# A change to a kernel

A Trainium2 kernel in Tile. Each change is traced through the code before it is run; then its result is given, and at the end why.

## The inputs

From the reference program:

~~~python
D_MODEL = 1024
BATCH = 1
SEQ = 512
DEPTH = 2
DEC_BATCH = 8
DEC_SEQ = 4
PAST_LEN = 1024
PAGE_SIZE = 128
N_A_LAYERS = DEPTH // 2
N_B_LAYERS = DEPTH - N_A_LAYERS
SSM_INNER = 2 * D_MODEL
SSM_HEAD_DIM = 64
SSM_HEADS = SSM_INNER // SSM_HEAD_DIM
SSM_GROUPS = 4
SSM_HEADS_PER_GROUP = SSM_HEADS // SSM_GROUPS
SSM_STATE = 128
CONV_WIDTH = 4
CONV_DIM = SSM_INNER + 2 * SSM_GROUPS * SSM_STATE
SSM_CHUNK = 128
SSM_IN_DIM = SSM_INNER + CONV_DIM + SSM_HEADS
ATT_HEAD_DIM = 128
KV_HEADS = D_MODEL // ATT_HEAD_DIM
WINDOWS = (128, 512, 2048)
DILATIONS = (1, 4, 16)
N_DIL_GROUPS = len(WINDOWS)
Q_HEADS = N_DIL_GROUPS * KV_HEADS
Q_WIDTH = Q_HEADS * ATT_HEAD_DIM
ATT_WIDTH = KV_HEADS * ATT_HEAD_DIM
B_IN_DIM = Q_WIDTH + ATT_WIDTH
WINDOW_MAX = max(WINDOWS)
N_BUCKETS = 32
MAX_DISTANCE = WINDOW_MAX
NORM_EPS = 1e-5
NEG_INF = -1e30
kernel_name = "yoco_ssd_dilated_window_step"
_drawn_inputs = setup_inputs
def setup_inputs(seed: int = 0) -> dict:
    key = jax.random.key(seed)
    ks = jax.random.split(key, 24)
    nrm = jax.random.normal
    f32 = jnp.float32
    n_old = min(WINDOW_MAX, PAST_LEN)
    dt0 = jnp.exp(jax.random.uniform(ks[0], (N_A_LAYERS, SSM_HEADS), f32)
                  * (math.log(0.1) - math.log(0.001)) + math.log(0.001))
    return {
        "x_prompt": nrm(ks[1], (BATCH, SEQ, D_MODEL), f32),
        "x_sample": nrm(ks[2], (DEC_BATCH, DEC_SEQ, D_MODEL), f32),
        "state_ssm": 0.5 * nrm(ks[3], (N_A_LAYERS, DEC_BATCH, SSM_HEADS, SSM_HEAD_DIM, SSM_STATE), f32),
        "state_conv": nrm(ks[4], (N_A_LAYERS, DEC_BATCH, CONV_WIDTH - 1, CONV_DIM), f32),
        "cache_kv": nrm(ks[5], (DEC_BATCH, n_old, 2, KV_HEADS, ATT_HEAD_DIM), f32),
        "a_norm": 1.0 + 0.02 * nrm(ks[6], (N_A_LAYERS, D_MODEL), f32),
        "a_w_in": nrm(ks[7], (N_A_LAYERS, D_MODEL, SSM_IN_DIM), f32) * D_MODEL ** -0.5,
        "a_conv_w": nrm(ks[8], (N_A_LAYERS, CONV_WIDTH, CONV_DIM), f32) * CONV_WIDTH ** -0.5,
        "a_conv_b": 0.02 * nrm(ks[9], (N_A_LAYERS, CONV_DIM), f32),
        "a_dt_bias": dt0 + jnp.log(-jnp.expm1(-dt0)),
        "a_A_log": jnp.log(jax.random.uniform(ks[10], (N_A_LAYERS, SSM_HEADS), f32, 1.0, 16.0)),
        "a_D": 1.0 + 0.02 * nrm(ks[11], (N_A_LAYERS, SSM_HEADS), f32),
        "a_gate_norm": 1.0 + 0.02 * nrm(ks[12], (N_A_LAYERS, SSM_INNER), f32),
        "a_w_out": nrm(ks[13], (N_A_LAYERS, SSM_INNER, D_MODEL), f32) * SSM_INNER ** -0.5,
        "rel_bias": 0.5 * nrm(ks[14], (N_BUCKETS, Q_HEADS), f32),
        "kv_norm": 1.0 + 0.02 * nrm(ks[15], (D_MODEL,), f32),
        "w_kv": nrm(ks[16], (D_MODEL, 2 * ATT_WIDTH), f32) * D_MODEL ** -0.5,
        "b_norm": 1.0 + 0.02 * nrm(ks[17], (N_B_LAYERS, D_MODEL), f32),
        "b_w_in": nrm(ks[18], (N_B_LAYERS, D_MODEL, B_IN_DIM), f32) * D_MODEL ** -0.5,
        "b_w_out": nrm(ks[19], (N_B_LAYERS, ATT_WIDTH, D_MODEL), f32) * ATT_WIDTH ** -0.5,
        "final_norm": 1.0 + 0.02 * nrm(ks[20], (D_MODEL,), f32),
    }
def setup_inputs(seed=0):
    import zlib
    import numpy as np
    out = dict(_drawn_inputs(seed))
    spreads = {}
    factors = {'a_D': 5.432, 'a_gate_norm': 4.046, 'kv_norm': 2.857, 'b_norm': 8.0, 'final_norm': 2.95}
    for name, (base, spread) in spreads.items():
        noise = np.random.default_rng([zlib.crc32(name.encode()), seed]).standard_normal(out[name].shape)
        drawn = base * np.exp(spread * noise) if base else spread * noise
        out[name] = __import__('jax').numpy.asarray(drawn.astype(out[name].dtype))
    for name, factor in factors.items():
        out[name] = (out[name] * factor).astype(out[name].dtype)
    return out
~~~

## The kernel

This version passes the check below. Parts that the changes do not touch are left out, as marked.

~~~python
import math
from contextlib import ExitStack
import numpy as np
import concourse.bacc as bacc
import concourse.bass as bass
import concourse.tile as tile
from concourse import mybir
from concourse._compat import with_exitstack
from concourse.masks import make_identity
F32 = mybir.dt.float32
F32R = mybir.dt.float32r
AF = mybir.ActivationFunctionType
ALU = mybir.AluOpType
AX = mybir.AxisListType
D = 1024
SEQ = 512
NB = 8
TS = 4
T = SEQ + NB * TS
HA = 256
HB = T - HA
KD = D // 128
# ... lines 23 to 27 left out
CONV = 3072
NCT = CONV // 128
ATH = 8
PAST = 1024
NU = 640
SK = NU + TS
V0N = 32 * 63
V1N = 160
VN = V0N + 2 * V1N
# ... lines 37 to 51 stand in the diff
    nf = np.maximum(n, 1).astype(np.float32)
    large = 16 + (np.log(nf / np.float32(16.0)) / np.float32(math.log(2048 / 16)) * np.float32(16.0)).astype(np.int32)
    return np.where(n < 16, n, np.minimum(large, 31))
def _one_hot(dist, valid):
    oh = np.zeros((33, dist.size), np.float32)
    d = np.where(valid, dist, 0).reshape(-1)
    v = valid.reshape(-1)
    col = np.arange(d.size)
    oh[_bucket(d)[v], col[v]] = 1.0
# ... lines 61 to 65 left out
def _bias_one_hots():
    r = np.arange(4)[:, None, None, None]
    pb = np.arange(2)[None, :, None, None]
    rk = np.arange(4)[None, None, :, None]
    x = np.arange(63)[None, None, None, :]
    d0 = 4 * (31 - x) + (r - rk) + 128 * (1 - pb)
# ... lines 72 to 79 left out
    for dil, nw in ((1, 128), (4, 128), (16, 128)):
        for t in range(TS):
            dd = PAST + t - pos
            smp.append(_one_hot(dd, (dd >= 0) & (dd % dil == 0) & (dd // dil <= nw)))
    return np.concatenate(parts, 1), np.stack(smp, 1)
def _consts():
# ... lines 86 to 98 left out
    for c, lo in ((0, (row >= 8) & (row < 12)), (2, (row >= 4) & (row < 8)), (4, np.arange(128) >= 33)):
        hl[:, c] = lo
        hl[:, c + 1] = 1 - 2 * lo
# ... lines 102 to 104 left out
def tile_yoco_step(
    ctx: ExitStack,
    tc: tile.TileContext,
    xT, w_in, w_dt, w_out, wkv, wb, wo, gains, convp, dconst, dskip, sconv, s0, ck, cv,
    rel, ohp, ohs, cst, seg,
    yT, kvT, convT, ssmP, ssmS,
):
    nc = tc.nc
    dma = nc.sync.dma_start
# ... lines 114 to 117 left out
    hold = tc.keep_in_program_order
    def mm(*a, **k):
        pin(nc.tensor.matmul(*a, **k))
    def transpose(*a):
        pin(nc.tensor.transpose(*a))
    const = ctx.enter_context(tc.tile_pool(name="const", bufs=1))
    slab = ctx.enter_context(tc.tile_pool(name="slab", bufs=SLAB))
    wpool = ctx.enter_context(tc.tile_pool(name="wpool", bufs=2))
    psum = ctx.enter_context(tc.tile_pool(name="psum", bufs=1, space=bass.MemoryType.PSUM))
    dram = ctx.enter_context(tc.tile_pool(name="dram", bufs=1, space=bass.MemoryType.DRAM))
    def half(name, dt=F32, shape=(128, 4, T)):
        return slab.tile(list(shape), dt, name=name, tag="s")
    def pj(name, cols=512):
        return psum.tile([128, cols], F32, name=name, tag="pj", bufs=3)
    def pss(name, shape=(128, 512)):
        return psum.tile(list(shape), F32, name=name, tag="ss", bufs=5)
    def f32(ap):
# ... lines 135 to 143 stand in the diff
    ones = const.tile([128, 128], F32, name="ones")
    nc.vector.memset(ones, 1.0)
    inv = const.tile([128, 2], F32, name="inv")
    nc.vector.memset(inv[:, 0:1], 1.0 / D)
    nc.vector.memset(inv[:, 1:2], 0.25 / INNER)
    inv_d, inv_i = inv[:, 0:1], inv[:, 1:2]
    epst = const.tile([128, 1], F32, name="epst")
    nc.vector.memset(epst, EPS)
    warm = const.tile([128, 1], F32, name="warm")
    nc.scalar.activation(warm, epst, AF.Sqrt)
    csts = const.tile([128, 166], F32, name="csts")
    nc.gpsimd.dma_start(csts, cst)
    tri, smask, sel, hls = csts[:, 0:128], csts[:, 128:144], csts[:, 144:160], csts[:, 160:166]
    def fetch_w(src):
        raw = wpool.tile([128, 8, 128], F32, name="wraw", bufs=3)
        dma(raw, src)
        return raw
    def split_w(raw, both=None, lo_eng=nc.vector, fixed=False):
        if both is None:
            hi = wpool.tile([128, 8, 128], F32R, name="whi", bufs=2)
            lo = wpool.tile([128, 8, 128], F32R, name="wlo", bufs=2)
        else:
            hi, lo = both[:, 0], both[:, 1]
        a = nc.scalar.activation(hi, raw, AF.Copy)
        b = lo_eng.tensor_tensor(lo, raw, f32(hi), op=ALU.subtract)
        if fixed:
            hold(a)
            hold(b)
        return hi, lo
    def load_w(src, both=None, lo_eng=nc.vector):
        raw = fetch_w(src)
        with tc.high_priority():
            return split_w(raw, both, lo_eng)
    def hi_lo_rows(out, src, c, rows=128):
        nc.scalar.activation(out, src, AF.Copy, scale=hls[0:rows, c + 1:c + 2])
        nc.vector.scalar_tensor_tensor(out, src, hls[0:rows, c:c + 1], f32(out), op0=ALU.mult, op1=ALU.add)
# ... lines 180 to 182 left out
    def proj_steps(p, ws, act_h, act_l, c0, c1, k0=0, k1=None):
        n = len(ws) * 8
        o = p[:, 0:c1 - c0]
        for k in range(k0, n if k1 is None else k1):
            hi, lo = ws[k // 8]
            ah, al = act_h[k // 4][:, k % 4, c0:c1], act_l[k // 4][:, k % 4, c0:c1]
            mm(o, hi[:, k % 8, :], ah, start=k == 0, stop=False)
            yield
            mm(o, hi[:, k % 8, :], al, start=False, stop=False)
            yield
            mm(o, lo[:, k % 8, :], ah, start=False, stop=k == n - 1)
            yield
    def full(*a, **k):
        for _ in proj_steps(*a, **k):
            pass
    BLK = (0, 128, 256, 384, T - 128)
    def ms_add(ms, sq, inv, first, last):
        for b, c0 in enumerate(BLK):
            mm(ms[:, b:b + 1], sq[:, c0:c0 + 128], inv, start=first and b == 0, stop=last, skip_group_check=True)
    def rstd_of(ms):
        sd = const.tile([128, 5], F32, name="sd", bufs=2)
        nc.scalar.activation(sd, ms[:, 0:5], AF.Sqrt, bias=epst)
        nc.vector.reciprocal(sd, sd)
        dgl = half("dg", shape=(128, 4, 136))
# ... lines 207 to 211 left out
        ra, rb = pss("ra"), pss("rb")
        mm(ra.rearrange("p (a b) -> p a b", a=4), ones, dg, start=True, stop=True)
        mm(rb[:, 0:32].rearrange("p (a b) -> p a b", a=4), ones, dl, start=True, stop=True)
        rs = const.tile([128, T], F32, name="rstd", tag="rstd", bufs=2)
        nc.scalar.copy(rs[:, 0:SEQ], ra)
        nc.vector.tensor_copy(rs[:, SEQ:T], rb[:, 0:32])
        return rs
    def rstd_fin(ms, n, b0s, dg, scale=1.0, later=False, keep=lambda ins: ins):
        nb = len(b0s)
        sd = const.tile([128, 5], F32, name="sd", bufs=2)
        keep(nc.scalar.activation(sd[:, 0:nb], ms[:, 0:nb], AF.Sqrt, bias=epst, scale=scale))
        keep(nc.vector.reciprocal(sd[:, 0:nb], sd[:, 0:nb]))
        for b, b0 in enumerate(b0s):
            w = min(128, n - 128 * b)
            keep(nc.vector.tensor_scalar(dg[:, 128 * b:128 * b + w], ident[:, 128 - w:128], sd[:, b:b + 1], None,
                                         op0=ALU.mult))
        def spread():
            rp = pss("rp")
            mm(rp[:, 0:n], ones, dg[:, 0:n], start=True, stop=True)
            return rp
        return spread if later else spread()
    h1d = dram.tile([128, KD, T], F32, name="h1d")
# ... lines 234 to 240 left out
    vnd = dram.tile([NB, TS, ATH, 128], F32, name="vnd")
    def dap(t, off, ap):
        a = t[:]
        return bass.AP(tensor=a.tensor, offset=a.offset + off, ap=ap)
    actx = ExitStack()
    wk = actx.enter_context(tc.tile_pool(name="wk_a", bufs=2))
    ac = actx.enter_context(tc.tile_pool(name="ac", bufs=1))
    def tt(name, cols=T):
        return wk.tile([128, cols], F32, name=name, tag="t", bufs=4)
# ... lines 250 to 258 stand in the diff
    dma(dcs, dconst)
    tm = half("tm").rearrange("p a b -> p (a b)")
    segm = tm[:, 0:136]
    dma(segm, seg)
    cvp = ac.tile([128, NCT, 5], F32, name="cvp")
    dma(cvp, convp)
    scv = ac.tile([128, NCT, NB, 3], F32, name="scv")
    dma(scv, sconv)
    dsk = ac.tile([128, 16], F32, name="dsk")
    dma(dsk, dskip)
    cvo = ac.tile([128, NCT, 27], F32, name="cvo")
    sqx = [half("sqx0"), half("sqx1")]
    def x_square(i, c0, c1):
        hold(nc.scalar.activation(sqx[i][:, :, c0:c1], x_t[i][:, :, c0:c1], AF.Square))
    def x_sum(i, c0, c1):
        sq = sqx[i][:, :, c0:c1]
        hold(nc.vector.tensor_tensor(sq[:, 0:2], sq[:, 0:2], sq[:, 2:4], op=ALU.add))
        hold(nc.vector.tensor_tensor(sq[:, 0], sq[:, 0], sq[:, 1], op=ALU.add))
    def x_means(ms, i, c0, c1, one=False):
        n = c1 - c0
        b0s = [min(128 * b, n - 128) for b in range((n + 127) // 128)]
        for b, b0 in enumerate(b0s):
# ... lines 281 to 341 stand in the diff
    dec = ac.tile([128, 12, NH], F32, name="dec")
    nega = ac.tile([128, 1], F32, name="nega")
    dp = [None]
    def dt_proj():
        dp[0] = pss("dp")
        for k in range(KD):
            for j in range(4):
                xk = x_t[k // 4][:, k % 4, :]
                o = dp[0][32 * j:32 * j + 32]
                mm(o[:, 0:128], wd[:, k, :], xk[:, 128 * j:128 * j + 128], start=k == 0, stop=False, skip_group_check=True)
                mm(o[:, 128:136], wd[:, k, :], xk[:, SEQ + 8 * j:SEQ + 8 * j + 8], start=False, stop=k == KD - 1,
                   skip_group_check=True)
    def dt_chain():
        nc.vector.tensor_scalar(t0, dp[0][:, 0:136], dcs[:, 0:1], None, op0=ALU.add)
        nc.vector.scalar_tensor_tensor(t1, t0, -1.0, t0, op0=ALU.mult, op1=ALU.min)
        nc.scalar.activation(t2, t1, AF.Exp)
        tc.keep_in_program_order(nc.scalar.activation(nega, dcs[:, 1:2], AF.Exp))
        nc.vector.tensor_scalar(t3, t2, 1.0, None, op0=ALU.add)
        nc.scalar.activation(t1, t3, AF.Ln)
        nc.vector.tensor_scalar(t3, t3, -1.0, 1e-30, op0=ALU.add, op1=ALU.max)
        nc.vector.reciprocal(t3, t3)
        nc.vector.tensor_tensor(t1, t1, t2, op=ALU.mult)
        nc.vector.tensor_tensor(t1, t1, t3, op=ALU.mult)
        nc.vector.tensor_scalar(t3, t2, -0.5, 1.0, op0=ALU.mult, op1=ALU.add)
        nc.vector.tensor_tensor(t3, t3, t2, op=ALU.mult)
        nc.vector.tensor_tensor(t1, t1, t3, op=ALU.max)
        nc.vector.scalar_tensor_tensor(t0, t0, 0.0, t1, op0=ALU.max, op1=ALU.add)
        nc.vector.tensor_scalar(t1, t0, nega, -1.0, op0=ALU.mult, op1=ALU.mult)
        nc.vector.tensor_tensor_scan(t2, segm, t1, 0.0, op0=ALU.mult, op1=ALU.add)
        nc.scalar.activation(t3, t2, AF.Exp)
        for c0, n, w in ((0, 1, 128), (128, 2, TS)):
            v = t2[:, c0:c0 + n * w].rearrange("p (n w) -> p n w", w=w)
            o = t4[:, c0:c0 + n * w].rearrange("p (n w) -> p n w", w=w)
            nc.vector.tensor_tensor(o, v[:, :, w - 1:w].to_broadcast([128, n, w]), v, op=ALU.subtract)
        nc.scalar.activation(t4, t4, AF.Exp)
        nc.vector.tensor_tensor(t4, t4, t0, op=ALU.mult)
        dma(acd, t2[:, 0:128])
        dma(ecd, t3[:, 0:128])
        for j in range(4):
            rows = slice(32 * j, 32 * j + 32)
            dma(asd[:, 8 * j:8 * j + 8], t2[rows, 128:136])
            dma(esd[:, 8 * j:8 * j + 8], t3[rows, 128:136])
            dma(dap(eld, (4 + 2 * j) * NH, [[1, NH], [NH, 2]]), t3[rows, 131:136:4])
        dma(dap(eld, 0, [[1, 128], [1, 1]]), t3[:, 127:128])
        dma(dec, dap(eld, 0, [[0, 128], [1, 12 * NH]]))
        nc.gpsimd.memset(pads, 0.0)
        for i, s in enumerate((t2, t0, t4)):
            for r in range(2):
                thrice(pads[:, i, 64 * r:64 * r + 64].rearrange("p (b c) -> p b c", c=32), s[:, 128:136])
    def tok_transposes():
        tp = pss("tp", (128, 4, 128))
        for i, s in enumerate((t2, t0, t4)):
            transpose(tp[:, i, :], s[:, 0:128], ident)
        nc.scalar.copy(tok[:, 0:4].rearrange("p c i h -> p i c h"), tp[:, 0:3].rearrange("p i (c h) -> p i c h", h=NH))
        yield
        tq = pss("tq", (128, 4, 128))
        for i in range(3):
            transpose(tq[:, i, :], pads[:, i, :], ident)
        for r in range(2):
            rows = slice(64 * r, 64 * r + 64)
            tv = tq[rows, 0:3].rearrange("p i (q r h) -> p i q r h", r=2, h=NH)[:, :, :, r, :]
# ... lines 403 to 415 stand in the diff
        o = tt("co", n)
        nc.scalar.activation(o, cb[:, 0:n], AF.Identity, scale=cvp[:, ti, 0:1], bias=cvp[:, ti, 4:5])
        for k in range(1, 4):
            nc.vector.scalar_tensor_tensor(o, cb[:, k:k + n], cvp[:, ti, k:k + 1], o, op0=ALU.mult, op1=ALU.add)
        th = cb[:, 0:n]
        nc.scalar.activation(th, o, AF.Tanh)
        nc.vector.scalar_tensor_tensor(out[:, 0:SEQ], th[:, 0:SEQ], 1.0, o[:, 0:SEQ], op0=ALU.add, op1=ALU.mult)
        nc.vector.scalar_tensor_tensor(out[:, SEQ:T].rearrange("p (b c) -> p b c", c=TS), samp(th), 1.0, samp(o),
                                       op0=ALU.add, op1=ALU.mult)
    def samp(a):
        v = a[:, SEQ + 3:SEQ + 4]
        return bass.AP(tensor=v.tensor, offset=v.offset, ap=[v.ap[0], [7, NB], [1, TS]])
    def bc(ap, n):
        return ap[:, :, None].to_broadcast([ap.shape[0], ap.shape[1], n])
    BT, CT = half("BT"), half("CT")
    v_t = [None] * 4
# ... lines 432 to 438 stand in the diff
            xs_t[ti // 4] = half("xs")
        return xs_t[ti // 4][:, ti % 4, :]
    def conv_tile(ti, w):
# ... lines 442 to 448 stand in the diff
            uz_t[g] = half("uz")
        th = tt("zth")
# ... lines 451 to 459 stand in the diff
    def gate_skip(g):
        v, xs = v_t[g], xs_t[g]
        for i in range(4):
            vi = v[:, i, :]
            nc.vector.scalar_tensor_tensor(vi, xs[:, i, :], dsk[:, 4 * g + i:4 * g + i + 1], vi, op0=ALU.mult, op1=ALU.add)
        v_done.add(g)
        for i in range(z_done.get(g, 0)):
            gate_mul_a(g, i)
    def gate_mul_a(g, i):
        vi, uz = v_t[g][:, i, :], uz_t[g][:, i, :]
        last = g == 3
        (nc.vector if last else nc.gpsimd).tensor_tensor(vi, vi, uz, op=ALU.mult)
# ... lines 472 to 474 left out
        sq = tt("sq")
        nc.scalar.activation(sq, vi, AF.Square)
        if last and i == 3:
            sq_last.append(sq)
        else:
            nc.gpsimd.tensor_tensor(ssq, ssq, sq, op=ALU.add)
    sq_last = []
    grp = {}
    def ssm_chunk(g, c):
        if c == 0:
            v_t[g] = half("v")
# ... lines 486 to 490 left out
        dma(m_t, dap(acd, (32 * c + 8 * g) * 128, [[0, 128], [128, 8], [1, 128]]))
        for h in range(8):
            nc.scalar.activation(m_t[:, h, :], m_t[:, h, :], AF.Relu, scale=-1.0,
                                 bias=tok[:, c, 0, 8 * g + h:8 * g + h + 1])
        nc.scalar.activation(m_t, m_t, AF.Exp, scale=-1.0)
        cbp = pss("cbp")
        transpose(cbp[:, 128:256], BT[:, g, cc], ident)
        mm(cbp[:, 0:128], BT[:, g, cc], CT[:, g, cc], start=True, stop=True)
        xp = pss("xp", (128, 4, 128))
# ... lines 500 to 502 left out
        nc.scalar.copy(bt, cbp[:, 128:256])
# ... lines 504 to 512 left out
        if c:
            ea = wk.tile([128, 4, 128], F32, name="ea", bufs=1)
            for s in range(2):
                dma(ea[64 * s:64 * s + 64], dap(ecd, (32 * c + 8 * g + s) * 128, [[0, 64], [256, 4], [1, 128]]))
        yield
        csp = pss("csp", (128, 8, HP))
        mm(csp.rearrange("p a b -> p (a b)"), bt, xdd.rearrange("p a b -> p (a b)"), start=True, stop=True)
        st = G["st"]
        sn = wk.tile([128, 8, HP], F32, name="st")
        if c:
            nc.gpsimd.tensor_tensor(sn, st, bc(dec[:, c, hs], HP), op=ALU.mult)
            nc.vector.tensor_tensor(sn, csp, sn, op=ALU.add)
            yo = pss("yo", (128, 4, 128))
            for i in range(4):
                mm(yo[:, i, :], st[:, 2 * i:2 * i + 2, :].rearrange("p a b -> p (a b)"), CT[:, g, cc],
                   start=True, stop=True)
            nc.vector.tensor_tensor(ea, yo, ea, op=ALU.mult)
        else:
            nc.scalar.copy(sn, csp)
        G["st"] = sn
        yd = pss("yd", (128, 4, 128))
        for i in range(4):
            for s in range(2):
                mm(yd[64 * s:64 * s + 64, i, :], xdt[:, 2 * i + s, :], m_t[:, 2 * i + s, :], start=True, stop=True)
        if c == 0:
            nc.scalar.copy(v[:, :, cc], yd)
        else:
            nc.vector.tensor_tensor(v[:, :, cc], yd, ea, op=ALU.add)
        if c == 3:
            nc.scalar.dma_start(ssmP[:, 512 * g:512 * g + 512], sn.rearrange("p a b -> p (a b)"))
    def ssm_quad(g, q):
        xs, v, G = xs_t[g], v_t[g], grp[g]
        hs = slice(8 * g, 8 * g + 8)
        if q == 0:
# ... lines 547 to 554 left out
            dma(as_, dap(asd, 8 * g * 32, [[0, 128], [32, 8], [1, 32]]))
            es = wk.tile([128, 4, 32], F32, name="es", bufs=1)
            for s in range(2):
                dma(es[64 * s:64 * s + 64], dap(esd, (8 * g + s) * 32, [[0, 64], [64, 4], [1, 32]]))
# ... lines 559 to 562 left out
        for jp in range(2):
            s_t.append(wk.tile([128, 2, 512], F32, name="s0", bufs=2))
            dma(s_t[jp], s0[g, :, 4 * q + 2 * jp:4 * q + 2 * jp + 2, :])
# ... lines 566 to 570 left out
        cbp = pss("cbp")
        transpose(cbp[:, 128:256], bq, ident)
        mm(cbp[:, 0:16], bq, CT[:, g, SEQ + 16 * q:SEQ + 16 * q + 16], start=True, stop=True)
        xp = pss("xp", (128, 4, 128))
        for i in range(4):
            transpose(xp[:, i, :], xpd[:, i].rearrange("p a b -> p (a b)"), ident)
        yo = pss("yos")
        for j in range(4):
            mm(yo[32 * j:32 * j + 32, :], cp[:, q, j, :], s_t[j // 2][:, j % 2, :], start=True, stop=True)
        bt = wk.tile([128, 128], F32R, name="btr", bufs=1)
        hi_lo_rows(bt, cbp[:, 128:256], 0)
        cbm = wk.tile([128, 16], F32, name="cbs")
        with tc.high_priority():
            nc.vector.tensor_tensor(cbm, cbp[:, 0:16], smask, op=ALU.mult)
        yos = wk.tile([128, 512], F32, name="yos", bufs=1)
        nc.scalar.copy(yos, yo)
        xph = xp.rearrange("p a (h d) -> p (a h) d", d=HP)
        xdt = wk.tile([128, 8, HP], F32, name="xdt", tag="xd", bufs=3)
        with tc.high_priority():
            nc.vector.tensor_tensor(xdt, xph, bc(tok[:, 4 + q, 1, hs], HP), op=ALU.mult)
        xdd = wk.tile([128, 8, HP], F32, name="xdd", tag="xd", bufs=3)
        with tc.high_priority():
# ... lines 593 to 595 left out
        ms = wk.tile([128, 8, 16], F32, name="ms")
        nc.vector.tensor_tensor(ms, as_[:, :, sq_], bc(tok[:, 4 + q, 0, hs], 16), op=ALU.subtract)
        nc.vector.tensor_scalar(ms, ms, 0.0, None, op0=ALU.min)
        nc.scalar.activation(ms, ms, AF.Exp)
        nc.vector.tensor_tensor(ms, ms, cbm[:, None, :].to_broadcast([128, 8, 16]), op=ALU.mult)
# ... lines 601 to 604 left out
        yds = pss("yds", (128, 4, 16))
        for i in range(4):
            for s in range(2):
                mm(yds[64 * s:64 * s + 64, i, :], xdt[:, 2 * i + s, :], ms[:, 2 * i + s, :], start=True, stop=True)
        yot = pss("yot", (128, 4, 4, 32))
# ... lines 610 to 615 left out
        nc.vector.tensor_tensor(v[:, :, SEQ + 16 * q:SEQ + 16 * q + 16], yds,
                                tmp.rearrange("p i j t -> p i (j t)"), op=ALU.add)
        def update(j):
            up = pss("up", (128, 8, HP))
            mm(up.rearrange("p a b -> p (a b)"), bt[32 * j:32 * j + 32, :],
               xr[32 * j:32 * j + 32].rearrange("p a b -> p (a b)"), start=True, stop=True)
            sv = s_t[j // 2][:, j % 2, :].rearrange("p (a b) -> p a b", b=HP)
            nc.vector.tensor_tensor(sv, up, sv, op=ALU.add)
# ... lines 624 to 626 left out
            update(j)
        yield
        update(3)
    def v_split(g, i):
        gg = g_gate[:, 4 * g + i:4 * g + i + 1]
        if i == 0:
            v_h[g], v_l[g] = half("vh", F32R), half("vl", F32R)
        nc.scalar.activation(v_h[g][:, i, :], v_t[g][:, i, :], AF.Copy, scale=gg)
        nc.vector.scalar_tensor_tensor(v_l[g][:, i, :], v_t[g][:, i, :], gg, f32(v_h[g][:, i, :]),
# ... lines 636 to 644 stand in the diff
                nxt = load_w(w_in[i + 1])
            yield from (conv_tile if kind == "x" else z_tile)(t, w)
            if kind == "x" and t == 3:
                yield from tok_transposes()
            if kind == "z" and t in (13, 14):
                for j in range(4):
                    v_split(t - 13, j)
    def run(n):
        for _ in range(n):
            if next(fill, 0) == 0:
# ... lines 655 to 675 stand in the diff
        if u < len(units):
            live.append(units[u][0](*units[u][1]))
            next(live[u])
        run(pace // 2)
        if u:
            next(live[u - 1], 0)
            run(pace - pace // 2)
            next(live[u - 1], 0)
            if u == len(units):
                run(10000)
            if u % 6 == 0:
                gate_skip(u // 6 - 1)
        else:
            run(pace - pace // 2)
    run(10000)
    dma(convT, cvo)
# ... lines 692 to 694 left out
    ms = pss("ms")
    actx.close()
    bctx = ExitStack()
    wk = bctx.enter_context(tc.tile_pool(name="wk_b", bufs=2))
# ... lines 699 to 703 left out
    h_h = [half("hh0", F32R), half("hh1", F32R)]
    h_l = [half("hl0", F32R), half("hl1", F32R)]
    hss = wk.tile([128, T], F32, name="hss", bufs=1)
    sqs = [None]
    def h1_tile(m, pa, pb):
        xk = wk.tile([128, T], F32, name="xk", bufs=2)
        dma(xk, xT[:, m, :])
        hm = h1[m // 4][:, m % 4, :]
        nc.vector.tensor_tensor(blk(hm[:, 0:HA], 2), perm(pa[:, 0:HA], 2), perm(rs_v[:, 0:HA], 2), op=ALU.mult)
        nc.vector.tensor_tensor(blk(hm[:, HA:SEQ], 2), perm(pb[:, 0:SEQ - HA], 2), perm(rs_v[:, HA:SEQ], 2), op=ALU.mult)
        nc.vector.tensor_tensor(hm[:, SEQ:T], pb[:, SEQ - HA:HB], rs_v[:, SEQ:T], op=ALU.mult)
        nc.vector.tensor_tensor(blk(hm[:, 0:SEQ], 4), blk(hm[:, 0:SEQ], 4), perm(xk[:, 0:SEQ], 4), op=ALU.add)
        nc.vector.tensor_tensor(hm[:, SEQ:T], hm[:, SEQ:T], xk[:, SEQ:T], op=ALU.add)
        hh, hl = h_h[m // 4][:, m % 4, :], h_l[m // 4][:, m % 4, :]
        nc.scalar.activation(hh, hm, AF.Copy, scale=g_kv[:, m:m + 1])
        nc.vector.scalar_tensor_tensor(hl, hm, g_kv[:, m:m + 1], f32(hh), op0=ALU.mult, op1=ALU.subtract)
# ... lines 720 to 724 left out
        if m < KD - 1:
            nc.gpsimd.tensor_tensor(hss, hss, sq, op=ALU.add)
        sqs[0] = sq
    def load_out(m):
        return [load_w(w_out[m, :, 0:8, :]), load_w(w_out[m, :, 8:16, :])]
    def bias_tables():
        rl = wk.tile([66, 96], F32, name="rl", tag="tv", bufs=1)
        relt = wk.tile([66, 96], F32R, name="relt", bufs=1)
        for i in range(2):
            dma(rl[33 * i:33 * i + 33, :], rel.rearrange("p a b -> p (a b)"))
# ... lines 735 to 748 left out
        nxt = fetch(0)
        yield
        for q in range(8):
            oh, nxt = nxt, fetch(q + 1)
            if q < 2:
                ov = wk.tile([32, VN // 2], F32, name="ov", tag="tv", bufs=1)
                c = 0
                while c < VN // 2:
# ... lines 757 to 759 left out
                    bp_ = pss("bvp")
                    mm(bp_[0:32, 0:n], relt[:, g, :], oh[:, c:c + n], start=True, stop=True)
# ... lines 762 to 764 left out
                dma(bvd[:, :, q * (VN // 2):(q + 1) * (VN // 2)], ov[0:8, None, :].to_broadcast([8, 32, VN // 2]))
# ... lines 766 to 768 left out
            for i in range(2):
                b0, b1 = pss("bs0"), pss("bs1")
                mm(b0[0:32, 0:512], relt[:, g, :], oh[:, i, 0:512], start=True, stop=True)
                mm(b1[0:32, 0:SK - 512], relt[:, g, :], oh[:, i, 512:SK], start=True, stop=True)
                nc.vector.tensor_copy(bsr[:, i, 0:512], b0[0:32])
                nc.scalar.copy(bsr[:, i, 512:SK], b1[0:32, 0:SK - 512])
                yield
            dma(bsd[:, g, t:t + 2, :], bsr[0:8])
    tables = bias_tables()
    nxt = load_out(0)
    prev = None
    for m in range(KD):
        w = nxt
        pa, pb = pj("pa"), pj("pb")
        if m == 0:
            full(pa, w, v_h, v_l, 0, HA, 0, 12)
            full(pb, w, v_h, v_l, HA, T, 0, 12)
            full(pa, w, v_h, v_l, 0, HA, 12, 15)
            full(pb, w, v_h, v_l, HA, T, 12, 15)
            ms_add(ms, ssq, inv_i, True, False)
            ms_add(ms, sq_last[0], inv_i, False, True)
            full(pa, w, v_h, v_l, 0, HA, 15)
            full(pb, w, v_h, v_l, HA, T, 15)
            nxt = load_out(1)
            prev = pa, pb
            continue
        if m == 1:
            full(pa, w, v_h, v_l, 0, HA, 0, 5)
            rs_v = rstd_of(ms)
            h1_tile(0, *prev)
            full(pa, w, v_h, v_l, 0, HA, 5)
        else:
            full(pa, w, v_h, v_l, 0, HA)
        if m + 1 < KD:
            nxt = load_out(m + 1)
        full(pb, w, v_h, v_l, HA, T)
        h1_tile(m, pa, pb)
        next(tables, 0)
    KT = [half("kt0"), half("kt1")]
    Vb = [half("vb0", shape=(128, 4, 4, 128)), half("vb1", shape=(128, 4, 4, 128))]
    Vr = [half("vr0", shape=(128, 4, 4, 128)), half("vr1", shape=(128, 4, 4, 128))]
    vsn = wk.tile([32, ATH, 128], F32, name="vsn", bufs=1)
    def v_out(h, pa, pb):
        vt = wk.tile([128, T], F32, name="vt", bufs=3)
        nc.vector.tensor_tensor(vt[:, 0:HA], pa[:, 0:HA], rs_h[:, 0:HA], op=ALU.mult)
        nc.vector.tensor_tensor(vt[:, HA:T], pb[:, 0:HB], rs_h[:, HA:T], op=ALU.mult)
        dma(kvT[:, 8 + h, :], vt)
        yield
        vp = pss("vp", (128, 4, 128))
        vsp = pss("vsp")
# ... lines 819 to 821 left out
        nc.scalar.copy(Vb[h // 4][:, :, h % 4, :], vp)
        nc.scalar.copy(vsn[:, h, :], vsp[0:32, 0:128])
# ... lines 824 to 830 left out
    def k_out(h, pa, pb):
        kt = KT[h // 4][:, h % 4, :]
        nc.vector.tensor_tensor(kt[:, 0:HA], pa[:, 0:HA], rs_h[:, 0:HA], op=ALU.mult)
        nc.vector.tensor_tensor(kt[:, HA:T], pb[:, 0:HB], rs_h[:, HA:T], op=ALU.mult)
        dma(kvT[:, h, :], kt)
        yield
    order = [(v_out, h, 8 + h) for h in range(ATH)] + [(k_out, h, h) for h in range(ATH)]
    nxt = load_w(wkv[8])
    prev = iter(())
    for i, (f, h, wi) in enumerate(order):
        w = [nxt]
        pa, pb = pj("pa"), pj("pb")
        if i == 0:
            full(pa, w, h_h, h_l, 0, HA, 0, 7)
            nxt = load_w(wkv[order[1][2]])
            full(pb, w, h_h, h_l, HA, T, 0, 7)
            full(pa, w, h_h, h_l, 0, HA, 7)
            ms = pss("ms")
            ms_add(ms, hss, inv_d, True, False)
            ms_add(ms, sqs[0], inv_d, False, True)
            full(pb, w, h_h, h_l, HA, T, 7)
            prev = pa, pb
            continue
        if i == 1:
            full(pa, w, h_h, h_l, 0, HA, 0, 5)
            rs_h = rstd_of(ms)
            prev = v_out(0, *prev)
            next(prev)
            full(pa, w, h_h, h_l, 0, HA, 5)
        else:
            full(pa, w, h_h, h_l, 0, HA, 0, 5)
            next(prev, 0)
            full(pa, w, h_h, h_l, 0, HA, 5)
        if i + 1 < len(order):
            nxt = load_w(wkv[order[i + 1][2]])
        full(pb, w, h_h, h_l, HA, T, 0, 4)
        next(prev, 0)
        next(tables, 0)
        full(pb, w, h_h, h_l, HA, T, 4)
        if i == 1:
            next(prev, 0)
        prev = f(h, pa, pb)
# ... lines 873 to 877 left out
        if i == 8:
            dma(vnd[:].rearrange("b t h d -> (b t) h d"), vsn)
    b_h, b_l = [half("bh0", F32R)], [half("bl0", F32R)]
    b_h.append(half("bh1", F32R))
    b_l.append(half("bl1", F32R))
    for k in range(KD):
# ... lines 884 to 887 left out
        nc.scalar.activation(hh, tmp, AF.Copy)
        nc.vector.tensor_tensor(hl, tmp, f32(hh), op=ALU.subtract)
    for i in range(2):
        dma(h1d[:, 4 * i:4 * i + 4, :], h1[i])
    bctx.close()
    bctx = ExitStack()
    wk = bctx.enter_context(tc.tile_pool(name="wk_d", bufs=2))
    y_t = [half("y0"), half("y1")]
    o_s = half("os", shape=(128, 2, ATH, 128))
    lse = wk.tile([128, 16], F32, name="lse", bufs=1)
    lsm = wk.tile([128, 16], F32, name="lsm", bufs=1)
    u_s = wk.tile([128, ATH, NB * TS], F32, name="us", bufs=1)
    y_s = wk.tile([128, ATH, NB * TS], F32, name="ys", bufs=1)
    qpad = [wk.tile([128, NB, 32], F32, name=f"qpad{i}", bufs=1) for i in range(2)]
# ... lines 902 to 904 left out
    scale = 1.0 / math.sqrt(128.0)
    qp_t = {}
    y_h, y_l = [None, None], [None, None]
    def q_proj(h, g, w):
# ... lines 909 to 911 left out
        pa, pb = pj("pa"), pj("pb")
        yield from proj_steps(pa, [w], b_h, b_l, 0, HA)
        nc.scalar.activation(qp[:, g, 0:HA], pa[:, 0:HA], AF.Copy, scale=scale)
        yield from proj_steps(pb, [w], b_h, b_l, HA, T)
        nc.scalar.activation(qp[:, g, HA:SEQ], pb[:, 0:SEQ - HA], AF.Copy, scale=scale)
# ... lines 917 to 920 left out
        for c0, c1 in ((HA, T), (0, HA)):
# ... lines 922 to 935 left out
    def gate_mul(h, c0=0, c1=SEQ):
# ... lines 937 to 959 left out
    def attend(h, n):
# ... lines 961 to 969 left out
        k0 = max(0, n - 1) * 128
# ... lines 971 to 1005 left out
        nc.scalar.activation(on, pv, AF.Copy, scale=mx[:, 3:4])
# ... lines 1007 to 1024 left out
    def sample(h, q):
# ... lines 1026 to 1054 left out
        for jp in range(2):
            vc.append(wk.tile([128, 2, 5, 128], F32, name="vc", bufs=2))
            dma(vc[jp], cv[h, q, :, 2 * jp:2 * jp + 2, :, :])
        yield
        w1, w2 = pss("w1", (128, 4, 128)), pss("w2", (128, 2, 128))
# ... lines 1060 to 1128 left out
    def filler():
        nxt = load_w(wb[tiles[0][2]])
        for i, (f, a, _) in enumerate(tiles):
            w = nxt
            if i + 1 < len(tiles):
                nxt = load_w(wb[tiles[i + 1][2]])
            yield from f(*a, w)
        yield from out_proj()
    def out_proj():
# ... lines 1138 to 1147 left out
        def norm_sum(part, c0, c1):
            n = c1 - c0
            b0s = (0, 128, n - 128) if n > 256 else (0, 128)
            ms = pss("ms")
# ... lines 1152 to 1156 left out
        def norm_mul(sums, part, c0, c1):
            ms, n, b0s = sums
            rs = rstd_fin(ms, n, b0s, dgs[part])
# ... lines 1160 to 1165 left out
        for part, (c0, c1) in enumerate(parts):
            n = c1 - c0
            acc = accs[part]
            for m in range(KD):
# ... lines 1170 to 1172 left out
                if part and m == 0:
                    sums = norm_sum(0, *parts[0])
# ... lines 1175 to 1184 left out
    def run(n):
        for _ in range(n):
            if next(fill, 0) == 0:
                return
# ... lines 1189 to 1243 left out
        "w_in": wtiles(wa[:, :5120], KD)[order],
# ... lines 1245 to 1286 left out
def kernel(**inputs):
# ... lines 1288 to 1290 left out
    ins = [nc.dram_tensor(k, arrays[k].shape, mybir.dt.from_np(arrays[k].dtype), kind="ExternalInput").ap() for k in _IN]
# ... lines 1292 to 1296 left out
~~~

## The check

Each version is built for the chip and then run in the instruction-level simulator with its race detector on. The run must end, and the outputs must be finite and agree with the reference within bounds. A version can fail by a data race, a semaphore race, a deadlock, NaN or inf, wrong values, a read of memory that it has not written, or a refusal by the build. The simulator fills memory that was never written with NaN and refuses most reads of bytes that still belong to an earlier tile. Tile gives a tile its slot at its first write; tiles of one tag take their slots in the order in which the code first writes them, while other ready work may be reordered; a deadlock over slots is found when the kernel is built. The race detector takes semaphore waits and drains, with what follows from them, as order. Queue order serves between TensorE's matmuls and transposes, except in the row-tile case below; on another engine it does not order a compute instruction's write after an earlier compute instruction's read, whatever the distance. It also counts as data races, when nothing orders them, two engines on one PSUM bank and 32-partition quadrant, reads included; two matmuls from different row tiles of one tiling mode into one bank and quadrant; and two Pool instructions in which different Q7 cores both read or both write the same 16 partitions, the cores being counted from each operand's start partition. A wait on an engine's compute instruction covers its earlier compute instructions. Most reads of SBUF or PSUM bytes last written under another tensor's name are refused, padding included.

## Change 1, to the kernel above

~~~diff
--- before.py
+++ after.py
@@ -37,15 +37,17 @@
 EPS = 1e-5
 NEG = -1e30
 SLAB = 13
-Z_AT = {1: range(0, 4), 2: range(4, 6), 3: range(6, 16)}
+Z_AT = {1: range(2, 4), 2: range(4, 6), 3: range(6, 16)}
 IN_ORDER = []
 for _g in range(4):
     IN_ORDER += [("x", 16 + _g), ("x", 20 + _g)] + [("x", 4 * _g + _i) for _i in range(4)]
+    if _g == 0:
+        IN_ORDER[3:3] = [("z", 0), ("z", 1)]
     IN_ORDER += [("z", _i) for _i in Z_AT.get(_g, ())]
 OCN = 1
-POOL_A = (0, 1, 2)
+POOL_A = (0, 1, 2, 3)
 POOL_B = (0, 1, 2)
-PRO, OFF, PACE = 7, 14, (72, 62, 64, 44)
+PRO, OFF, PACE = 9, 8, (57, 62, 64, 44)
 LA, FA, FB = 2, 14, 15
 def _bucket(dist):
     n = np.maximum(dist, 0)
@@ -135,9 +137,8 @@
         return ap.bitcast(F32)
     x_t = [half("x0"), half("x1")]
     gn = const.tile([128, 56], F32, name="gn")
-    for i in range(2):
-        dma(x_t[i][:, :, 0:HA], xT[:, 4 * i:4 * i + 4, 0:HA])
     dma(gn, gains)
+    dma(x_t[0][:, :, 0:HA], xT[:, 0:4, 0:HA])
     g_a, g_gate, g_kv, g_b, g_f = gn[:, 0:8], gn[:, 8:24], gn[:, 24:32], gn[:, 32:40], gn[:, 40:48]
     ident = const.tile([128, 128], F32, name="ident")
     make_identity(nc, ident)
@@ -250,9 +251,11 @@
     x_h = [half("xh0", F32R), half("xh1", F32R)]
     x_l = [half("xl0", F32R), half("xl1", F32R)]
     w_raw = [fetch_w(w_in[0])]
+    dma(x_t[1][:, :, 0:HA], xT[:, 4:8, 0:HA])
+    w_raw.append(fetch_w(w_in[1]))
     for i in range(2):
         dma(x_t[i][:, :, HA:T], xT[:, 4 * i:4 * i + 4, HA:T])
-    w_raw += [fetch_w(w_in[1]), fetch_w(w_in[2])]
+    w_raw.append(fetch_w(w_in[2]))
     wd = wk.tile([128, 8, 32], F32, name="wd", bufs=1)
     dma(wd, w_dt)
     dcs = ac.tile([128, 2], F32, name="dcs")
@@ -281,61 +284,110 @@
             mm(ms[:, b:b + 1], sqx[i][:, 0, c0 + b0:c0 + b0 + 128], inv_d, start=i + b == 0, stop=one or i == 1,
                skip_group_check=True)
         return ms, n, b0s
-    def x_mul(k, c0, c1, rs):
-        xk = x_t[k // 4][:, k % 4, c0:c1]
-        hold(nc.vector.scalar_tensor_tensor(xk, xk, g_a[:, k:k + 1], rs[:, 0:c1 - c0], op0=ALU.mult, op1=ALU.mult))
-        hold(nc.scalar.activation(x_h[k // 4][:, k % 4, c0:c1], xk, AF.Copy))
-    def x_low(k, c0, c1, eng):
-        i, k = k // 4, k % 4
-        hold(eng.tensor_tensor(x_l[i][:, k, c0:c1], x_t[i][:, k, c0:c1], f32(x_h[i][:, k, c0:c1]), op=ALU.subtract))
+    def evac(o, p, rs):
+        if rs is None:
+            nc.scalar.copy(o, p)
+        else:
+            hold(nc.vector.tensor_tensor(o, p, rs, op=ALU.mult))
+    def by_row(t, c0):
+        return t[:, c0:c0 + NB * TS].rearrange("p (b c) -> p b c", c=TS)
+    def conv_in(ti, pa, rs=None):
+        cb = tt("cb", 3 + SEQ + NB * 7)
+        cs = cb[:, 3 + SEQ:].rearrange("p (b c) -> p b c", c=7)
+        nc.gpsimd.memset(cb[:, 0:3], 0.0)
+        nc.gpsimd.tensor_copy(cs[:, :, 0:3], scv[:, ti])
+        evac(cb[:, 3:3 + HA], pa[:, 0:HA], None if rs is None else rs[:, 0:HA])
+        return cb, cs
+    def conv_in2(cbs, pb, rs=None):
+        cb, cs = cbs
+        evac(cb[:, 3 + HA:3 + SEQ], pb[:, 0:SEQ - HA], None if rs is None else rs[:, HA:SEQ])
+        evac(cs[:, :, 3:7], by_row(pb, SEQ - HA), None if rs is None else by_row(rs, SEQ))
+    first = [16, 20, 0]
+    def part(t, k, c0, c1):
+        return t[k // 4][:, k % 4, c0:c1]
+    def raw_high(k0, k1, c0, c1):
+        for k in range(k0, k1):
+            hold(nc.scalar.activation(part(x_h, k, c0, c1), part(x_t, k, c0, c1), AF.Copy, scale=g_a[:, k:k + 1]))
+    def raw_low(k0, k1, c0, c1):
+        for k in range(k0, k1):
+            hold(nc.vector.scalar_tensor_tensor(part(x_l, k, c0, c1), part(x_t, k, c0, c1), g_a[:, k:k + 1],
+                                                f32(part(x_h, k, c0, c1)), op0=ALU.mult, op1=ALU.subtract))
+    def x_mul(k0, k1, c0, c1):
+        for k in range(k0, k1):
+            xk = part(x_t, k, c0, c1)
+            hold(nc.vector.scalar_tensor_tensor(xk, xk, g_a[:, k:k + 1], rs_x[:, c0:c1], op0=ALU.mult, op1=ALU.mult))
+    def x_high(c0, c1):
+        for k in range(KD):
+            hold(nc.scalar.activation(part(x_h, k, c0, c1), part(x_t, k, c0, c1), AF.Copy))
+    def x_low(c0, c1, pool):
+        for k in range(KD):
+            hold((nc.gpsimd if k in pool else nc.vector).tensor_tensor(
+                part(x_l, k, c0, c1), part(x_t, k, c0, c1), f32(part(x_h, k, c0, c1)), op=ALU.subtract))
+    def passes(p, w, c0, c1, one=True, two=True, low_last=False):
+        hi, lo = w
+        o = p[:, 0:c1 - c0]
+        second, third = ((lo, x_h), (hi, x_l)) if low_last else ((hi, x_l), (lo, x_h))
+        for k in range(KD if one else 0):
+            mm(o, hi[:, k, :], part(x_h, k, c0, c1), start=k == 0, stop=False)
+            mm(o, second[0][:, k, :], part(second[1], k, c0, c1), start=False, stop=False)
+        for k in range(KD if two else 0):
+            mm(o, third[0][:, k, :], part(third[1], k, c0, c1), start=False, stop=k == KD - 1)
+    def sums_of(c0, c1):
+        ms = pss("ms")
+        for i in range(2):
+            sums = x_means(ms, i, c0, c1)
+        return sums
+    dga, dgb = tt("dgx"), tt("dgx")
+    rs_x = const.tile([128, T], F32, name="rstd", tag="rstd", bufs=2)
     pinned[0] = True
-    ms = pss("ms")
+    raw_high(0, 4, 0, HA)
+    w_first = [split_w(w_raw[0], None, nc.gpsimd, True)]
+    raw_high(4, 8, 0, HA)
+    raw_low(0, 8, 0, HA)
     for i in range(2):
         x_square(i, 0, HA)
         x_sum(i, 0, HA)
-        sums = x_means(ms, i, 0, HA)
-    w_first = [split_w(w_raw[0], None, nc.gpsimd, True)]
-    rpa = rstd_fin(*sums, tt("dgx"), later=True, keep=hold)
+    w_first.append(split_w(w_raw[1], None, nc.gpsimd, True))
+    pp = [pj("pa"), pj("pb"), pj("pa")]
+    passes(pp[0], w_first[0], 0, HA)
     x_square(0, HA, T)
+    rpa = rstd_fin(*sums_of(0, HA), dga, later=True, keep=hold)
+    raw_high(0, 4, HA, T)
+    raw_low(0, 4, HA, T)
+    w_first.append(split_w(w_raw[2], half("w2", F32R, (128, 2, 8, 128)), nc.gpsimd, True))
+    passes(pp[1], w_first[1], 0, HA)
+    hold(nc.scalar.copy(rs_x[:, 0:HA], rpa()[:, 0:HA]))
+    x_square(1, HA, T)
+    raw_high(4, 8, HA, T)
+    passes(pp[2], w_first[2], 0, HA)
+    cbs = [conv_in(first[i], pp[i], rs_x) for i in range(2)]
     x_sum(0, HA, T)
-    x_square(1, HA, T)
-    rpa = rpa()
-    pp = [pj("pa"), pj("pb"), pj("pa")]
-    def x_part(c0, c1, rs, pool, between=lambda: None):
-        for k in range(KD):
-            x_mul(k, c0, c1, rs)
-        between()
-        for k in range(KD):
-            x_low(k, c0, c1, nc.gpsimd if k in pool else nc.vector)
-    def passes(p, w, c0, c1, hi_only, do_first=True, do_last=True):
-        hi, lo = w
-        o = p[:, 0:c1 - c0]
-        if do_first:
-            for k in range(KD):
-                mm(o, hi[:, k, :], x_h[k // 4][:, k % 4, c0:c1], start=k == 0, stop=False)
-                mm(o, *((hi[:, k, :], x_l[k // 4][:, k % 4, c0:c1]) if hi_only else
-                        (lo[:, k, :], x_h[k // 4][:, k % 4, c0:c1])), start=False, stop=False)
-        if do_last:
-            for k in range(KD):
-                mm(o, *((lo[:, k, :], x_h[k // 4][:, k % 4, c0:c1]) if hi_only else
-                        (hi[:, k, :], x_l[k // 4][:, k % 4, c0:c1])), start=False, stop=k == KD - 1)
-    def w_second():
-        w_first.append(split_w(w_raw[1], None, nc.gpsimd, True))
-        w_first.append(split_w(w_raw[2], half("w2", F32R, (128, 2, 8, 128)), nc.gpsimd, True))
-    x_part(0, HA, rpa, POOL_A)
-    w_second()
+    raw_low(4, 8, HA, T)
     x_sum(1, HA, T)
-    ms = pss("ms")
-    x_means(ms, 0, HA, T)
-    passes(pp[0], w_first[0], 0, HA, False)
-    sums = x_means(ms, 1, HA, T)
-    rpb = rstd_fin(*sums, tt("dgx"), later=True, keep=hold)
-    passes(pp[1], w_first[1], 0, HA, True, True, False)
-    rpb = rpb()
-    passes(pp[1], w_first[1], 0, HA, True, False, True)
-    x_part(HA, T, rpb, POOL_B)
+    x_mul(0, 2, 0, HA)
     hold(nc.gpsimd.tensor_scalar(cvp, cvp, 0.5, None, op0=ALU.mult))
     hold(nc.gpsimd.tensor_scalar(g_gate, g_gate, 0.5, None, op0=ALU.mult))
+    w_more = [split_w(fetch_w(w_in[3]), None, nc.gpsimd, True)]
+    pb0 = pss("pb0")
+    passes(pb0, w_first[0], HA, T, True, False)
+    rpb = rstd_fin(*sums_of(HA, T), dgb, later=True, keep=hold)
+    hold(nc.scalar.activation(warm, epst, AF.Tanh))
+    passes(pb0, w_first[0], HA, T, False, True)
+    hold(nc.scalar.copy(rs_x[:, HA:T], rpb()[:, 0:HB]))
+    x_mul(2, 8, 0, HA)
+    conv_in2(cbs[0], pb0, rs_x)
+    cbs.append(conv_in(first[2], pp[2], rs_x))
+    x_high(0, HA)
+    x_mul(0, 8, HA, T)
+    pb1 = pj("pb")
+    passes(pb1, w_first[1], HA, T)
+    conv_in2(cbs[1], pb1, rs_x)
+    x_low(0, HA, POOL_A)
+    w_more.append(split_w(fetch_w(w_in[4]), None, nc.gpsimd, True))
+    pb2 = pj("pb")
+    passes(pb2, w_first[2], HA, T)
+    x_high(HA, T)
+    x_low(HA, T, POOL_B)
     t0, t1, t2, t3, t4 = (tm[:, 136 * i:136 * i + 136] for i in range(1, 6))
     pads = tm[:, 816:1200].rearrange("p (a b) -> p a b", b=128)
     tok = ac.tile([128, 6, 3, NH], F32, name="tok")
@@ -403,13 +455,11 @@
             nc.scalar.copy(tok[rows, 4:6].rearrange("p q i h -> p i q h"), tv)
         yield
     def conv(ti, pa, pb, out):
-        cb = tt("cb", 3 + SEQ + NB * 7)
-        cs = cb[:, 3 + SEQ:].rearrange("p (b c) -> p b c", c=7)
-        nc.gpsimd.memset(cb[:, 0:3], 0.0)
-        nc.gpsimd.tensor_copy(cs[:, :, 0:3], scv[:, ti])
-        nc.scalar.copy(cb[:, 3:3 + HA], pa)
-        nc.scalar.copy(cb[:, 3 + HA:3 + SEQ], pb[:, 0:SEQ - HA])
-        nc.scalar.copy(cs[:, :, 3:7], pb[:, SEQ - HA:HB].rearrange("p (b c) -> p b c", c=TS))
+        cbs = conv_in(ti, pa)
+        conv_in2(cbs, pb)
+        conv_out(ti, cbs, out)
+    def conv_out(ti, cbs, out):
+        cb, cs = cbs
         nc.gpsimd.tensor_copy(cvo[:, ti, 0:3], cb[:, SEQ:SEQ + 3])
         nc.gpsimd.tensor_copy(cvo[:, ti, 3:27].rearrange("p (b c) -> p b c", c=3), cs[:, :, 4:7])
         n = SEQ + NB * 7
@@ -432,7 +482,7 @@
     xs_t, uz_t = {}, {}
     v_done, z_done = set(), {}
     ssq = ac.tile([128, T], F32, name="ssq")
-    def conv_out(ti):
+    def conv_dst(ti):
         if ti >= 16:
             return (BT if ti < 20 else CT)[:, ti % 4, :]
         if ti % 4 == 0:
@@ -442,7 +492,11 @@
         pa, pb = pj("pa"), pj("pb")
         yield from proj_steps(pa, [w], x_h, x_l, 0, HA)
         yield from proj_steps(pb, [w], x_h, x_l, HA, T)
-        conv(ti, pa[:, 0:HA], pb[:, 0:HB], conv_out(ti))
+        conv(ti, pa[:, 0:HA], pb[:, 0:HB], conv_dst(ti))
+    def z_part(g, i, th, p, c0, c1):
+        p = p[:, 0:c1 - c0]
+        nc.scalar.activation(th[:, c0:c1], p, AF.Tanh, scale=0.5)
+        nc.vector.scalar_tensor_tensor(uz_t[g][:, i, c0:c1], th[:, c0:c1], 1.0, p, op0=ALU.add, op1=ALU.mult)
     def z_tile(zi, w):
         g, i = zi // 4, zi % 4
         if i == 0:
@@ -451,9 +505,7 @@
         for c0, c1 in ((0, HA), (HA, T)):
             p = pj("pa" if c0 == 0 else "pb")
             yield from proj_steps(p, [w], x_h, x_l, c0, c1)
-            p = p[:, 0:c1 - c0]
-            nc.scalar.activation(th[:, c0:c1], p, AF.Tanh, scale=0.5)
-            nc.vector.scalar_tensor_tensor(uz_t[g][:, i, c0:c1], th[:, c0:c1], 1.0, p, op0=ALU.add, op1=ALU.mult)
+            z_part(g, i, th, p, c0, c1)
         z_done[g] = i + 1
         if g in v_done:
             gate_mul_a(g, i)
@@ -636,9 +688,9 @@
                                        op0=ALU.mult, op1=ALU.subtract)
     v_h, v_l = [None] * 4, [None] * 4
     def filler_a():
-        nxt = load_w(w_in[3])
+        nxt = load_w(w_in[5])
         for i, (kind, t) in enumerate(IN_ORDER):
-            if i < 3:
+            if i < 5:
                 continue
             w = nxt
             if i + 1 < len(IN_ORDER):
@@ -655,21 +707,25 @@
                 return
     units = [(f, (g, i)) for g in range(4) for f, i in
              ((ssm_chunk, 0), (ssm_chunk, 1), (ssm_quad, 0), (ssm_chunk, 2), (ssm_chunk, 3), (ssm_quad, 1))]
-    full(pp[2], [w_first[2]], x_h, x_l, 0, HA)
-    first = [16, 20, 0]
-    for i in range(3):
-        pa, pp[i] = pp[i], None
-        if i == 0:
-            pb = pss("pb0")
-        else:
-            pb = pj("pb")
-        passes(pb, w_first[i], HA, T, False)
-        conv(first[i], pa[:, 0:HA], pb[:, 0:HB], conv_out(first[i]))
-        if i == 1:
-            dt_proj()
+    conv_in2(cbs[2], pb2, rs_x)
+    uz_t[0] = half("uz")
+    ths = half("zth")
+    th = [ths[:, 0, :], ths[:, 1, :]]
+    dt_proj()
+    for c0, c1 in ((0, HA), (HA, T)):
+        for i in range(2):
+            p = pj("pa")
+            passes(p, w_more[i], c0, c1, low_last=True)
+            with tc.high_priority():
+                z_part(0, i, th[i], p, c0, c1)
+        if c0 == 0:
+            conv_out(first[0], cbs[0], conv_dst(first[0]))
             dt_chain()
+            conv_out(first[1], cbs[1], conv_dst(first[1]))
+    conv_out(first[2], cbs[2], conv_dst(first[2]))
+    z_done[0] = 2
     fill = filler_a()
-    run((PRO - 3) * 48 + OFF)
+    run((PRO - 5) * 48 + OFF)
     live = []
     for u in range(len(units) + 1):
         pace = PACE[min(u, len(units) - 1) // 6]
~~~

### Trace

1. Hunks, in order.
 - Constants: `Z_AT[1]` becomes 2..3, z0 and z1 enter `IN_ORDER` at index 3, and `POOL_A`, `PRO`, `OFF`, `PACE` change.
 - Loads: `gn` first, then x0; x1 0:HA comes after `w_raw[0]`; `w_raw` order shifts.
 - Prologue: x_h/x_l first hold unnormalised x·g, projections are scaled by `rs_x` on evacuation, then x_h/x_l are rewritten normalised. Tags touched: "pj" (3), "ss" (5), "t" (4), "rstd" (2), "whi"/"wlo" (2), "wraw" (3), "s" (13).
 - `conv` splits into `conv_in`, `conv_in2`, `conv_out`; the old `conv_out` becomes `conv_dst`; `z_part` is factored out.
 - `filler_a` starts at index 5; the prologue end does three convs, z0, z1 and dt, with a slab tile "zth".

2. Indices. For g=0, `IN_ORDER` is x16, x20, x0, z0, z1, x1, x2, x3. So `w_in[0..2]` match `first = [16, 20, 0]`, `w_in[3]` and `w_in[4]` are z0 and z1, and `load_w(w_in[5])` is x1, the first item with `i >= 5`. Z counts 2+2+2+10 = 16, none repeated. The host reorders by `order`, whose definition is left out. z2 later finds `uz_t[0]` set, with `z_done[0] = 2` before it.

3. Does a unit start before its filler tiles? The prologue runs 4·48+8 = 200 steps; x1..x3 and the token transposes need about 147. Group 1 (u=6) starts at 200+6·57 = 542; its six x tiles end near 435. Group 2 starts at 914, needs about 819. Group 3 starts at 1298, needs about 1203. Closed.

4. Mathematics of the raw projections. `raw_high` gives x·g rounded, `raw_low` the remainder. `passes` adds hi·x_h, hi·x_l, lo·x_h, with start at k=0 and stop at the last k. The token factor is constant down a column, so `tensor_tensor(o, p, rs)` gives the normalised projection. Widths: pa 0:256 with `rs[:, 0:HA]`; pb 0:256 with `rs[:, HA:SEQ]`; the 32 sample columns with `by_row(rs, SEQ)`, matching `cs[:, :, 3:7]`. One PSUM input per VectorE instruction; the Trainium skill's PSUM page allows at most one. `low_last` only swaps the two correction terms.

5. Rewriting in place: is x changed while raw values are still needed? `x_mul(0, 2, 0, HA)` follows `raw_high`, `raw_low` and both squares of 0:HA. `x_high(0, HA)` follows all three `passes(pp[i], ..., 0, HA)`. `x_mul(0, 8, HA, T)` follows `raw_low(4, 8, HA, T)` and both squares. `x_high(HA, T)` follows `passes(pb2, ...)`. All reads are written earlier in code, so Tile orders the overwrites after them. Ranges 0..2 and 2..8 cover every k once; `dt_proj` reads x_t after both halves.

6. Statistics. For n=288, b0s = (0, 128, 160); the last block uses w = 32 and `ident[:, 96:128]`, writing dg 256:288. `spread` reads exactly 0:288, all written. Bytes are defined. `rs_x` 0:HA is copied from `rpa()` before `conv_in`; HA:T from `rpb()` before `conv_in2`.

7. "pj": pp0, pp1, pp2 fill three banks. pb1 needs pp0, read by `conv_in` i=0 earlier. pb2 needs pp1, read by i=1. The first z tile needs pp2, read by `cbs.append(conv_in(first[2]...))`. The next two need pb1 and pb2, evacuated by `conv_in2(cbs[1]...)` and `conv_in2(cbs[2]...)` before the z loop. The fourth needs the first z tile, read by `z_part`. "ss": ms, rp, pb0, ms, rp make five; dp takes the first ms after its Sqrt. Closed.

8. "t": dga, cb0, cb1, dgb fill four. cb2 needs dga, dead after `rpa()`. The first "co" needs dgb, dead after `rpb()`. The second reuses cb0 or co0 after `conv_out(first[0])`. No cycle.

9. "s", first-write order: x0, x1, tm, xh0, xh1, xl0, xl1, sqx0, sqx1, w2 are ten; zth, uz and BT make thirteen. CT and xs take the two sqx slots, dead after the second `sums_of`. x0, x1, w2 and zth die before `v`. Fits.

10. "whi"/"wlo", two slots each. `w_first[0]` and `w_first[1]` take both; `w_first[2]` is in the slab. Then `w_more = [split_w(fetch_w(w_in[3]), ...)]` stands before `passes(pb0, w_first[0], HA, T, ...)`, which still reads slot 0. Is this a deadlock? The held ACT copy into hi waits for the last pb0 matmul that reads hi, and the held Pool subtraction into lo for the last pb0 matmul. Those matmuls need x_h and x_l of HA:T (held ACT and DVE work earlier than the split), the pb0 bank (free), and on PE the preceding `sums_of(HA, T)`, fed by `x_sum(1, HA, T)`, also earlier. The Sqrt of `rstd_fin` sits behind the waiting ACT copy, but its PE consumer `rpb()` is called after `passes(pb0, ..., False, True)`. So PE finishes pb0 without any later ACT or Pool result, slot 0 is released in both tags, and ACT and Pool resume.

11. That argument takes `keep_in_program_order` as ordering held instructions per engine. An order across all engines would put the pb0 matmuls behind the waiting copy and the build would find a cycle. Its definition is not printed; per-engine order is what the printed lines need, and no printed line shows a cross-engine one.

12. The second z weight takes slot 1 after `passes(pb1, w_first[1], HA, T)`, written earlier. "wraw": `w_in[3]` needs the first raw tile, read by its split; `w_in[4]` the second, likewise. Filler's `w_in[5]` takes slots after the z0 passes.

13. "rstd": rs_x, later rs_v, then rs_h in two slots; rs_x is dead after `conv_in2(cbs[2]...)`. No space grows: zth uses an existing slab slot, and the other new tiles share existing tags.

14. Engine legality. All new GpSimd operands (cb memset, scv copy, lo subtraction, x_low) are SBUF; PSUM is evacuated by ScalarE or VectorE. F32R outputs from ACT Copy with a scale pointer and from VectorE `scalar_tensor_tensor` already occur in `h1_tile`. `z_part` reads one PSUM tile first on ScalarE, then on VectorE, but VectorE needs `th` from ScalarE, so the bank is not read by both at once; the skill's PSUM page names such reads as collisions.

15. State and scaling. `cvp` is halved before every `conv_out`. `cvo` is copied from the scaled cb before Tanh overwrites it, and Tile tracks that overlap. `warm` is rewritten with Tanh and feeds nothing. `g_gate` is halved once.

16. Forecast. No wrong index, unwritten read or unordered access was found. The riskiest new access is the hi write of `w_more[0]` into the slot still read by pb0; it closes because the pb0 matmuls need no later ACT or Pool result. The residue is a build deadlock if held order spans engines. A pass is the likelier outcome.

Verdict before the run: it passes the check (chance of passing: 70 in 100).

### Result

The version passed the check.

## Why change 1 passed

A near version read memory that it had not written, or went out of bounds:

~~~text
RuntimeError: Attempt to read data for sbuf tensor tok_449 (id: 50) accessed memory that's uninitialized
~~~

From that version to this one:

~~~diff
--- before.py
+++ after.py
@@ -48,5 +48,5 @@
 POOL_A = (0, 1, 2, 3)
 POOL_B = (0, 1, 2)
-PRO, OFF, PACE = 7, 14, (72, 62, 64, 44)
+PRO, OFF, PACE = 9, 8, (57, 62, 64, 44)
 LA, FA, FB = 2, 14, 15
 def _bucket(dist):
@@ -709,16 +709,19 @@
              ((ssm_chunk, 0), (ssm_chunk, 1), (ssm_quad, 0), (ssm_chunk, 2), (ssm_chunk, 3), (ssm_quad, 1))]
     conv_in2(cbs[2], pb2, rs_x)
-    for i in range(2):
-        conv_out(first[i], cbs[i], conv_dst(first[i]))
+    uz_t[0] = half("uz")
+    ths = half("zth")
+    th = [ths[:, 0, :], ths[:, 1, :]]
     dt_proj()
-    dt_chain()
-    conv_out(first[2], cbs[2], conv_dst(first[2]))
-    uz_t[0] = half("uz")
-    th = [tt("zth"), tt("zth")]
     for c0, c1 in ((0, HA), (HA, T)):
         for i in range(2):
             p = pj("pa")
             passes(p, w_more[i], c0, c1, low_last=True)
-            z_part(0, i, th[i], p, c0, c1)
+            with tc.high_priority():
+                z_part(0, i, th[i], p, c0, c1)
+        if c0 == 0:
+            conv_out(first[0], cbs[0], conv_dst(first[0]))
+            dt_chain()
+            conv_out(first[1], cbs[1], conv_dst(first[1]))
+    conv_out(first[2], cbs[2], conv_dst(first[2]))
     z_done[0] = 2
     fill = filler_a()
~~~

The version holds because the prologue emits the writes of `tok` before the first unit reads it. `filler_a` skips five items of `IN_ORDER`, so it begins with x1, x2 and x3. Each yields 48 times (two `proj_steps` of 24), 144 in all; `tok_transposes` runs only after x3. Its first copy into `tok` is made in step 145 and its other two, one for each `r`, in step 146.

`run((PRO - 5) * 48 + OFF)` with `PRO, OFF` = 9, 8 makes 200 steps. Only then does `next(live[u])` start `ssm_chunk(0, 0)`, whose Relu takes `bias=tok[:, c, 0, ...]`.

The near version kept 7 and 14: 2·48+14 = 110 steps, which stop inside x3. The chunk was therefore written into the program before any write of `tok`. Tile can order a read after a write only where the code makes the write first, so no semaphore could help. The simulator refused the uninitialised `tok_449`; the message does not name the reader, likely that Relu.

The kernel before the change was protected by the same order: (7−3)·48+14 = 206 steps, with the same 146 needed.

`PACE` at 57 keeps group 1's start at 200+342 = 542, against tiles finished by 435. The rule comes from the code and the message.

The trace in hindsight. Step 3 decided it: it set 200 prologue steps against "about 147" (146 by recount) and carried the margins to groups 1, 2 and 3, which recount correctly. Step 16 ranks the hi write of `w_more[0]` as the riskiest access, whereas the near run broke on the step count of step 3.

The result settles the doubt of steps 10 and 11 for the build: no deadlock arises from that write. Step 11 rested on the definition of `keep_in_program_order`, which is not printed, and step 2 on `order`, which is left out; the passing values settle the latter for this input. A chip run: not run.

To carry over. When work is moved out of a generator that is advanced by a fixed number of steps, recount the steps to the last write that the next consumer needs, side yields included, and compare with the count run before it.
